# A change to a kernel

A Trainium2 kernel in Tile. Each change is traced through the code before it is run; then its result is given, and at the end why.

## The inputs

From the reference program:

~~~python
D_MODEL = 1024
BATCH = 1
SEQ = 2048
DEPTH = 2
GRID_W = 64
CTX_LEN = 256
HEAD_DIM = 64
BLOCK_Q = 128
ROPE_THETA = 10000.0
EPS = 1e-6
NEG_INF = -1e30
A_HEADS = 8
A_KV_HEADS = 2
B_HEADS = 8
NA_ROWS = 8
NA_COLS = 16
C_HEADS = 4
D_HEADS = 8
D_KV_HEADS = 2
D_WINDOW = 128
MIX_EVEN = (A_HEADS + B_HEADS) * HEAD_DIM
MIX_ODD = C_HEADS * 2 * HEAD_DIM + D_HEADS * HEAD_DIM
EVEN_SPLITS = (A_HEADS * HEAD_DIM, A_KV_HEADS * HEAD_DIM, A_KV_HEADS * HEAD_DIM,
               B_HEADS * HEAD_DIM, B_HEADS * HEAD_DIM, B_HEADS * HEAD_DIM, MIX_EVEN)
ODD_SPLITS = (C_HEADS * 2 * HEAD_DIM, C_HEADS * 2 * HEAD_DIM, C_HEADS * 2 * HEAD_DIM,
              D_HEADS * HEAD_DIM, D_KV_HEADS * HEAD_DIM, D_KV_HEADS * HEAD_DIM, MIX_ODD)
IN_EVEN = sum(EVEN_SPLITS)
IN_ODD = sum(ODD_SPLITS)
N_EVEN = (DEPTH + 1) // 2
N_ODD = DEPTH // 2
SCALE = HEAD_DIM ** -0.5
kernel_name = 'hybrid_prefix_dit_block'
_drawn_inputs = setup_inputs
def setup_inputs(seed: int = 0) -> dict:
    key = jax.random.key(seed)
    ks = jax.random.split(key, 17)
    f32 = jnp.float32
    def nrm(k, shape, s):
        return jax.random.normal(k, shape, f32) * s
    return {
        'x': nrm(ks[0], (BATCH, SEQ, D_MODEL), 1.0),
        'c': nrm(ks[1], (BATCH, D_MODEL), 1.0),
        'ctx': nrm(ks[2], (BATCH, CTX_LEN, D_MODEL), 1.0),
        'c_ctx': nrm(ks[3], (D_MODEL,), 1.0),
        'w_mod': nrm(ks[4], (DEPTH, D_MODEL, 3 * D_MODEL), 0.5 * D_MODEL ** -0.5),
        'b_mod': nrm(ks[5], (DEPTH, 3 * D_MODEL), 0.02),
        'w_in_even': nrm(ks[6], (N_EVEN, D_MODEL, IN_EVEN), D_MODEL ** -0.5),
        'w_out_even': nrm(ks[7], (N_EVEN, MIX_EVEN, D_MODEL), MIX_EVEN ** -0.5),
        'a_q_norm': 1.0 + nrm(ks[8], (N_EVEN, HEAD_DIM), 0.02),
        'a_k_norm': 1.0 + nrm(ks[9], (N_EVEN, HEAD_DIM), 0.02),
        'b_rpb': nrm(ks[10], (N_EVEN, B_HEADS, 2 * NA_ROWS - 1, 2 * NA_COLS - 1), 0.1),
        'w_in_odd': nrm(ks[11], (N_ODD, D_MODEL, IN_ODD), D_MODEL ** -0.5),
        'w_out_odd': nrm(ks[12], (N_ODD, MIX_ODD, D_MODEL), MIX_ODD ** -0.5),
        'c_lambda': nrm(ks[13], (N_ODD, 4, HEAD_DIM), 0.1),
        'c_subln': 1.0 + nrm(ks[14], (N_ODD, 2 * HEAD_DIM), 0.02),
        'd_sinks': nrm(ks[15], (N_ODD, D_HEADS), 0.5),
        'final_norm': 1.0 + nrm(ks[16], (D_MODEL,), 0.02),
    }
def setup_inputs(seed=0):
    import zlib
    import numpy as np
    out = dict(_drawn_inputs(seed))
    spreads = {}
    factors = {'ctx': 3.459,
     'b_mod': 4.96,
     'a_q_norm': 8.0,
     'a_k_norm': 8.0,
     'b_rpb': 42.059,
     'c_lambda': 8.0,
     'c_subln': 37.469,
     'd_sinks': 64.0,
     'final_norm': 8.107}
    for name, (base, spread) in spreads.items():
        noise = np.random.default_rng([zlib.crc32(name.encode()), seed]).standard_normal(out[name].shape)
        drawn = base * np.exp(spread * noise) if base else spread * noise
        out[name] = jnp.asarray(drawn.astype(out[name].dtype))
    for name, factor in factors.items():
        out[name] = (out[name] * factor).astype(out[name].dtype)
    return out
~~~

## The kernel

This version passes the check below. Parts that the changes do not touch are left out, as marked.

~~~python
import math
from contextlib import ExitStack
import concourse.bass as bass
import concourse.tile as tile
from concourse import mybir
from concourse.masks import make_identity
F32 = mybir.dt.float32
F16 = mybir.dt.float16
AF = mybir.ActivationFunctionType
ALU = mybir.AluOpType
AX = mybir.AxisListType
PSUM = bass.MemoryType.PSUM
DRAM = bass.MemoryType.DRAM
P = 128
DM = 1024
NLAT = 2048
NCTX = 256
NTOK = NLAT + NCTX
NT = NTOK // P
NPAIR = NT // 2
HD = 64
NIN = 3328
EPS = 1e-6
# ... lines 24 to 26 left out
LAM0 = 0.8 - 0.6 * math.exp(-0.3)
PIECES = [(0, 1024), (1024, 1024), (2048, 256)]
class Build:
# ... lines 30 to 39 left out
    paced = ((0, 8), (1, 4))
    mbufs = 4
    lead = 1
    hbufs = 4
    earlyA = 1000
    mp0 = 9
    mrate = 3
# ... lines 47 to 55 stand in the diff
    pin = False
    boost = 60
    pbufs = 3
    lvec = ()
    def __init__(self, ctx, nc, tc, I, out):
        self.ctx, self.nc, self.tc, self.I, self.out = ctx, nc, tc, I, out
        self.flip = 0
        self.consts()
    def pool(self, stack, name, bufs=1, space=None, side="left"):
        kw = {} if space is None else {"space": space}
        if space is None:
            kw["side"] = side
        if space != DRAM:
            kw["reuse_waits"] = "tile"
        return stack.enter_context(self.tc.tile_pool(name=name, bufs=bufs, **kw))
    def mm(self, out, l, r, s=True, e=True, skip=False):
        return self.nc.tensor.matmul(out=out, lhsT=l, rhs=r, start=s, stop=e, skip_group_check=skip)
    def consts(self):
        nc, I = self.nc, self.I
        cp = self.cp = self.pool(self.ctx, "const")
        dp = self.dp = self.pool(self.ctx, "scratch", space=DRAM)
        self.idf = cp.tile([P, P], F32, name="idf")
# ... lines 78 to 80 left out
        self.ones = cp.tile([P, P], F32, name="ones")
        nc.vector.memset(self.ones, 1.0)
        self.sel = cp.tile([P, 4], F32, name="sel")
# ... lines 84 to 86 left out
        self.mhalf = cp.tile([P, 32], F32, name="mhalf")
        nc.vector.memset(self.mhalf, -0.5)
        self.lnp = cp.tile([P, 1], F32, name="lnp")
        nc.vector.memset(self.lnp, LNP)
        self.mod = [cp.tile([P, 24, 2], F32, name=f"mod{l}") for l in range(2)]
        self.sc = [cp.tile([P, 2, 8], F32, name=f"sc{l}") for l in range(2)]
# ... lines 93 to 100 stand in the diff
        self.G = [dp.tile([NTOK, DM], F32, name=f"G{l}") for l in range(2)]
        self.y = [dp.tile([NTOK, DM], F32, name=f"y{l}") for l in range(2)]
        self.x1 = [dp.tile([256, DM], F32, name=f"x1_{p}") for p in range(NPAIR)]
    def small(self, name, w=1):
        return self.smp.tile([P, w], F32, name=name, tag=f"s{w}_{name}")
    def powm(self, out, in_, w):
        self.nc.gpsimd.tensor_tensor(out=out, in0=in_, in1=self.mhalf[:, :w], op=ALU.pow)
    def cvecs(self, sp):
        nc, I = self.nc, self.I
        cc = sp.tile([16, P], F32, name="cc")
        nc.sync.dma_start(out=cc[0:8], in_=I["c"].rearrange("o (k p) -> (o k) p", p=P))
        nc.sync.dma_start(out=cc[8:16], in_=I["c_ctx"].rearrange("(k p) -> k p", p=P))
# ... lines 113 to 116 left out
        ps = self.ptr.tile([P, 512], F32, name="ptr")
# ... lines 118 to 126 left out
    def mod_cols(self, l, j, wp, on_pe):
        nc = self.nc
        wt = wp.tile([P, 8, 256], F32, name="wmod")
# ... lines 130 to 148 left out
        ps = pool[0].tile([P, 512], F32, name=pool[1])
# ... lines 150 to 157 left out
        bias = self.bT[:, 24 * l + 2 * j:24 * l + 2 * j + 2].unsqueeze(2).broadcast_to([P, 2, 2])
# ... lines 159 to 172 left out
        rs = self.small("hrs")
# ... lines 174 to 178 left out
    def norm_from_sum(self, part, norm, rnorm, pool="ptr"):
        nc = self.nc
        ps = getattr(self, pool).tile([P, 512], F32, name=pool)
# ... lines 182 to 186 left out
    def rows(self, src, p, t):
        return src[(2 * p + t) * P:(2 * p + t + 1) * P, :]
    def src_rows(self, l, p, t):
        if l:
            return self.x1[p][t * P:(t + 1) * P, :]
        if p < NPAIR - 1:
            return self.I["x"][0, (2 * p + t) * P:(2 * p + t + 1) * P, :]
        return self.I["ctx"][0, t * P:(t + 1) * P, :]
# ... lines 195 to 203 left out
        ss = self.small("ss", 2) if n == 1 else self.small("ss4", 4)
# ... lines 205 to 218 left out
        rs = self.small("xrs", 2)
# ... lines 220 to 229 left out
                ps2 = self.pS.tile([P, 1024], F32, name="pS")
            ps = ps2[:, kk * 512:kk * 512 + 512] if kk < 2 else self.pT.tile([P, 512], F32, name="pT")
# ... lines 232 to 254 left out
        st = self.wst.tile([P, 8, ncol], F32, name="wst")
        self.wload = nc.sync.dma_start(out=st, in_=src.rearrange("(k p) j -> p k j", p=P))
        tiles = [wp.tile([P, 2, ncol], F16, name=f"{tag}", tag=tag) for _ in range(8)]
# ... lines 258 to 263 left out
        rs = self.small("wrs")
# ... lines 265 to 271 left out
        self.F[key] = norm
        return tiles
    def project(self, hT, W, pin):
        ps = self.pmm.tile([P, 512], F32, name="pmm")
# ... lines 276 to 302 left out
        C = self.rope_c[:, 2 * p:2 * p + 2].unsqueeze(2).broadcast_to([P, 2, nh, HD])
# ... lines 304 to 317 left out
        src = ps[:, :].rearrange("p (t x) -> p t x", t=2)[:, :, :nh * HD].rearrange("p t (h d) -> p t h d", d=HD)
        if rope and p < NPAIR - 1:
            src = self.rope(src, p, nh, nc.vector, nc.vector)[:, :, :nh]
        HL = self.tp.tile([P, 2, 4, 2, HD], F16, name="HL")
# ... lines 322 to 326 left out
        for sv, hv, lv in views:
# ... lines 328 to 331 left out
        src = ps[:, :].rearrange("p (t x) -> p t x", t=2)[:, :, :nh * HD].rearrange("p t (h d) -> p t h d", d=HD)
# ... lines 333 to 339 left out
        rs = self.small("rsq", 8)
# ... lines 341 to 349 left out
        HL = self.tp.tile([P, 2, 4, 2, HD], F16, name="HL")
        nc.scalar.copy(out=HL[:, :, :nh, 0], in_=xr)
# ... lines 352 to 371 left out
        src = ps[:, :].rearrange("p (t x) -> p t x", t=2)[:, :, c0:c0 + nh * d].rearrange("p t (h d) -> p h t d", d=d)
# ... lines 373 to 389 left out
    def col(self, name, w=1):
        return self.cp.tile([P, w], F32, name=name)
    def hf(self, l, key, c, name, extra=None):
        nc = self.nc
        t = self.col(name)
        nc.vector.tensor_scalar(out=t, in0=self.F[key], scalar1=self.hn[l], scalar2=c, op0=ALU.mult, op1=ALU.mult)
        if extra is not None:
            nc.vector.tensor_tensor(out=t, in0=t, in1=extra, op=ALU.mult)
        return t
    def pv(self, O, H, L, v, first, last, skip=False):
# ... lines 400 to 402 left out
    def t_block(self, Q, qs, segs, parts, tiles, nadd, add, esc, out, sink=None):
        nc = self.nc
        n = len(tiles)
        S = self.pS.tile([P, 1024], F32, name="pS")
# ... lines 407 to 409 left out
        for j, (c, w, bias) in enumerate(parts):
# ... lines 411 to 438 left out
        a, c0 = nadd * P, 0
        for part in (tiles[:min(nadd, 4)], tiles[min(nadd, 4):]):
            if not part:
                continue
            T = self.pT.tile([P, 512], F32, name="pT")
# ... lines 444 to 456 left out
        H = self.ap.tile([P, 896], F16, name="Ph", bufs=3)
        L = self.ap.tile([P, 896], F16, name="Pl", bufs=3)
        nc.scalar.copy(out=H[:, :n * P], in_=Sb[:, :n * P])
        nc.gpsimd.tensor_tensor(out=L[:, :n * P], in0=Sb[:, :n * P], in1=H[:, :n * P], op=ALU.subtract)
        yield
        O = self.pO.tile([P, 512], F32, name="pO")
# ... lines 463 to 552 left out
    def b_head(self, h, esc, esc8):
        nc = self.nc
        K = self.load_kq(0, 18 + h, "K")
        Q = self.load_kq(0, 10 + h, "Q")
        V = self.load_v(self.v64[0], 2 + h)
        UE, UI, VE, VI = self.b_bias(h, esc8)
        yb = self.yp.tile([P, NT, HD], F32, name="yb")
        cs, ct = self.segs(K, NLAT, 0, 256), self.tiles(K, V, (16, 17))
# ... lines 561 to 606 left out
        K, V = KV
        h = 4 * g + hq
        Q = self.load_kq(1, 16 + h, "Q")
# ... lines 610 to 627 left out
        def turn():
            if len(q) >= 1 and q[-1]:
                next(q[-1][0])
            if len(q) >= 2 and q[-2]:
                next(q[-2][0])
            yield True
            if len(q) >= self.depth:
                b = q.pop(0)
                if b:
                    for _ in b[0]:
                        pass
                    for f in b[1]:
                        f()
                yield True
        for blk, after in blocks:
# ... lines 643 to 665 left out
            mx = self.smf.tile([P, 5], F32, name="mx")
            for j in range(5):
                c, n = j * 512, min(512, NTOK - j * 512)
                ps = self.pM.tile([P, 512], F32, name="pM")
# ... lines 670 to 679 left out
        pz = self.pM.tile([P, 512], F32, name="pM")
# ... lines 681 to 689 left out
        S = self.pSs[1].tile([P, 1024], F32, name="pS")
        for j, kt in enumerate(kts):
# ... lines 692 to 696 left out
        H = self.wp.tile([P, 1024], F16, name="H", bufs=self.lag + 2)
        L = self.wp.tile([P, 1024], F16, name="L", bufs=self.lag + 2)
        nc.scalar.copy(out=H[:, :n], in_=Pm[:, :n])
        eng = nc.vector if g in self.lvec else nc.gpsimd
        eng.tensor_tensor(out=L[:, :n], in0=Pm[:, :n], in1=H[:, :n], op=ALU.subtract)
        return kts, H, L
    def r_values(self, kts, H, L, Ov, V, d):
        for j, kt in enumerate(kts):
# ... lines 705 to 727 left out
        def values():
            u, g, args, V = pend.pop(0)
            if g == 0:
                o = self.pO.tile([P, 512], F32, name="pO")
                self.Ov = o.rearrange("p (t x) -> p t x", t=2)
            self.r_values(*args, self.Ov, V, d)
            if g == 4:
                with self.tc.high_priority(offset=self.boost):
                    finish(u, self.Ov)
# ... lines 737 to 766 left out
            return self.pM.tile([P, 512], F32, name="pM")
        return self.pX.tile([P, 512], F32, name="pX")
    def out_pair(self, l, p, y2, W, gate, ks=range(8), src=None, xos=None, dst=None, base=0, maxima=None):
        nc = self.nc
        ks = list(ks)
        c0, c1 = (ks[0] - base) * P, (ks[-1] + 1 - base) * P
# ... lines 773 to 824 left out
        self.xos = out
# ... lines 826 to 828 left out
        ss = self.small("fss")
        nc.scalar.activation(out=junk, in_=xo, func=AF.Square, accum_out=ss)
        nc.vector.tensor_scalar(out=ss, in0=ss, scalar1=1.0 / DM, scalar2=EPS, op0=ALU.mult, op1=ALU.add)
        rs = self.small("frs")
# ... lines 833 to 835 left out
    def bcast(self, src, n, name, pool):
        t = pool.tile([P, n], F32, name=name)
        self.nc.sync.dma_start(out=t, in_=bass.AP(tensor=src.tensor, offset=src.offset, ap=[[0, P], [1, n]]))
        return t
    def layer_front(self, l, stack):
        nc, I = self.nc, self.I
# ... lines 842 to 855 left out
        xns, W = {}, None
# ... lines 857 to 878 left out
        for ci, (name, c0) in enumerate(chunks):
# ... lines 880 to 944 left out
            if ci == (2 if l == 0 else 0):
                mods.drain()
# ... lines 947 to 969 left out
        self.wst = self.pool(s, f"wst{l}", 1)
# ... lines 971 to 979 left out
        side = ("left", "right")[l]
# ... lines 981 to 988 left out
    def esc(self, name, l, kq, kk):
        nc = self.nc
        e = self.hf(l, kq, 0.125 * 2.0 ** -30, f"esc_{name}", self.F[kk])
        nc.vector.tensor_tensor(out=e, in0=e, in1=self.hn[l], op=ALU.mult)
        n = self.col(f"nesc_{name}")
        nc.vector.tensor_scalar(out=n, in0=e, scalar1=T15, scalar2=None, op0=ALU.mult)
        r = self.col(f"resc_{name}")
        nc.vector.reciprocal(out=r, in_=n)
        nc.vector.tensor_scalar(out=r, in0=r, scalar1=-1.0, scalar2=None, op0=ALU.mult)
        return e, None, r, n
# ... lines 999 to 1011 left out
        for _ in attn:
            pass
    def dense_kv(self, l, unit, vsrc, h, pool, w, tag):
        nc = self.nc
        KH = pool.tile([P, NTOK], F16, name=f"KH{tag}")
        KL = pool.tile([65, NTOK], F16, name=f"KL{tag}")
        nc.sync.dma_start(out=KH[0:64], in_=self.qk[l][unit, 0:64])
        nc.sync.dma_start(out=KH[64:128], in_=self.qk[l][unit, 0:64])
        nc.sync.dma_start(out=KL[0:64], in_=self.qk[l][unit, 64:128])
        nc.gpsimd.memset(KL[64:65], T15)
        if vsrc is None:
            return KH, KL
        V = pool.tile([P, NT, w], F16, name=f"V{tag}")
        nc.sync.dma_start(out=V, in_=vsrc[h])
        return KH, KL, V
    def layer0(self):
        nc, I = self.nc, self.I
        with ExitStack() as s:
# ... lines 1030 to 1072 left out
            def attn():
                self.attn_pools(0, s)
                self.bp = self.pool(s, "bias")
                self.cxp = self.pool(s, "cx", 2)
                self.mask_e = self.bp.tile([P, 2, 64], F32, name="mask_e")
                nc.sync.dma_start(out=self.mask_e, in_=I["mask_e"])
                self.b_tables()
                yield True
                yield from self.pipeline(blocks())
            self.interleave(self.layer_front(0, s), attn(), done, "vb0", self.rate0)
# ... lines 1083 to 1093 stand in the diff
            def prep():
                with ExitStack() as s2:
                    self.wst = self.pool(s2, "wstA", 2)
                    yield from self.out_weights(0, wo)
                for a in range(2):
                    gates[a] = yield from self.gate_row(0, a, wo, f"gate0{a}")
            filler.add(prep())
            def x0(p):
                return lambda t: self.src_rows(0, p, t)
            def x1(p):
                return lambda t: self.src_rows(1, p, t)
            def context():
                yc = [self.yp.tile([P, DM], F32, name=f"ya{t}") for t in range(2)]
# ... lines 1107 to 1112 left out
            def front(u):
                return self.r_front(0, u[1], u[0], kvs(u[1] // 4)[0])
            def back(u):
                qb, h = u
                if h == 0:
                    ya = [self.yp.tile([P, DM], F32, name=f"ya{t}") for t in range(2)]
                    cur[qb] = ya
                    for t in range(2):
                        gl = self.gp.tile([P, DM], F32, name=f"gl{t}")
# ... lines 1122 to 1127 left out
                    for t in range(2):
                        nc.vector.memset(ams[qb][t][:, 3:4], 1e-30)
                        nc.vector.tensor_reduce(out=ams[qb][t][:, 2:3], in_=ya[t][:, 512:1024], op=ALU.max, axis=AX.X,
                                                apply_absolute_value=True)
                return kvs(h // 4) + (self.escA,)
            def finish(u, O):
# ... lines 1134 to 1145 left out
                if h == 7 and qb == 7:
                    filler.drain()
# ... lines 1148 to 1156 left out
            filler.drain()
# ... lines 1158 to 1163 left out
    def out_src(self, l, k, n=1):
        return self.I["w_out_even" if l == 0 else "w_out_odd"][0][k * P:(k + n) * P]
    def out_norm(self, l):
# ... lines 1167 to 1169 left out
            t = self.wst.tile([P, 8, 256], F32, name="wst").rearrange("p k j -> p (k j)").rearrange("p (k j) -> p k j", k=2)
# ... lines 1171 to 1177 left out
        rs = self.small("wrs")
        self.F[f"wo{l}"] = self.col(f"F_wo{l}")
        self.norm_from_sum(s1, self.F[f"wo{l}"], rs)
        self.wsc = self.col(f"wsc_wo{l}")
        nc.vector.tensor_scalar(out=self.wsc, in0=rs, scalar1=T15, scalar2=None, op0=ALU.mult)
        self.gsc = self.col(f"gsc{l}")
        nc.vector.tensor_scalar(out=self.gsc, in0=self.F[f"wo{l}"], scalar1=2.0 ** -29, scalar2=None, op0=ALU.mult)
        yield
    def out_weights(self, l, wo):
        nc = self.nc
        self.W = [wo.tile([P, 2, DM], F16, name=f"wo{k}") for k in range(8)]
        for k in range(8):
            t = self.wst.tile([P, DM], F32, name="wst")
            nc.sync.dma_start(out=t, in_=self.out_src(l, k))
            i = nc.scalar.activation(out=self.W[k][:, 0], in_=t, func=AF.Copy, scale=self.wsc)
            j = nc.vector.scalar_tensor_tensor(out=self.W[k][:, 1], in0=t, scalar=self.wsc, in1=self.W[k][:, 0],
                                               op0=ALU.mult, op1=ALU.subtract)
            self.tc.keep_in_program_order(i)
            self.tc.keep_in_program_order(j)
            yield
    def gate_row(self, l, which, pool, name):
        nc = self.nc
        g = pool.tile([P, DM], F32, name=name)
        for hf in range(2):
            ps = self.pX.tile([P, 512], F32, name="pX")
            for k in range(4):
                c = self.mod[l][:, 16 + hf * 4 + k, which:which + 1]
                self.mm(ps[:, k * P:(k + 1) * P], c.broadcast_to([P, P]), self.idf)
# ... lines 1206 to 1233 stand in the diff
        self.zi = 0
        return wo, kv
    def layer1(self):
        nc, I = self.nc, self.I
        with ExitStack() as s:
            self.front_pools(1, s)
            self.sub = self.bcast(I["c_subln"], 128, "subln", self.cp)
            nc.vector.tensor_scalar(out=self.sub, in0=self.sub, scalar1=(1.0 - LAM0) * math.sqrt(P), scalar2=None, op0=ALU.mult)
            done = set()
            def blocks():
                for g in range(2):
                    assert f"qd{g}" in done
                    e = self.esc(f"d{g}", 1, f"1qd{g}", "1kvd")
                    K, V = self.load_kq(1, 24 + g, "K"), self.load_v(self.v64[1], g)
                    for hq in range(4):
                        yield from self.d_head(g, hq, (K, V), e)
            def attn():
# ... lines 1251 to 1253 left out
                nc.sync.dma_start(out=self.mask_d, in_=I["mask_d"])
                self.sinks = self.bcast(I["d_sinks"], 8, "sinks", bp)
                self.mask_t = self.kp.tile([P, 256], F32, name="mask_t")
                nc.sync.dma_start(out=self.mask_t, in_=I["mask_t"])
                yield True
                yield from self.pipeline(blocks())
            self.interleave(self.layer_front(1, s), attn(), done, "qd0", self.rate1)
# ... lines 1261 to 1368 stand in the diff
    def add(self, g):
        self.q.append(g)
    def step(self):
        while self.q:
            try:
                next(self.q[0])
                return
            except StopIteration:
                self.q.pop(0)
    def drain(self):
        while self.q:
            self.step()
def dit_block(nc, tc, I, out, upto=9, dbg=None):
# ... lines 1382 to 1391 left out
def position_tables():
# ... lines 1393 to 1396 left out
    ar = (t // 64).astype(f)[:, None] * inv
    ac = (t % 64).astype(f)[:, None] * inv
    rc = np.concatenate([np.cos(ar), np.cos(ar), np.cos(ac), np.cos(ac)], 1).astype(f)
    rs = np.concatenate([-np.sin(ar), np.sin(ar), -np.sin(ac), np.sin(ac)], 1).astype(f)
    lay = lambda a: np.ascontiguousarray(a.reshape(16, P, HD).transpose(1, 0, 2))
    c = np.arange(64)
    c0 = np.clip(c - 8, 0, 48)
    kc = np.arange(64)
# ... lines 1405 to 1420 left out
    I = {n: nc.dram_tensor(n, a.shape, mybir.dt.from_np(a.dtype), kind="ExternalInput").ap() for n, a in arrays.items()}
# ... lines 1422 to 1426 left out
~~~

## The check

Each version is built for the chip and then run in the instruction-level simulator with its race detector on. The run must end, and the outputs must be finite and agree with the reference within bounds. A version can fail by a data race, a semaphore race, a deadlock, NaN or inf, wrong values, a read of memory that it has not written, or a refusal by the build. The simulator fills memory that was never written with NaN and refuses most reads of bytes that still belong to an earlier tile. Tile gives a tile its slot at its first write; tiles of one tag take their slots in the order in which the code first writes them, while other ready work may be reordered; a deadlock over slots is found when the kernel is built.

## Change 1, to the kernel above

~~~diff
--- before.py
+++ after.py
@@ -47,9 +47,6 @@
     xat = 3
     wat = 3
     dvec = ()
-    rateC = 0.55
-    rateE = 2.0
-    rateF = 3.6
     cxh = 7
     order0 = "qb0 kb0 vb0 qb1 kb1 vb1 qa0 z2 qa1 kva z3 z0 z1"
     lag = 3
@@ -93,8 +90,10 @@
         self.sh = [cp.tile([P, 2, 8], F32, name=f"sh{l}") for l in range(2)]
         self.hn = [cp.tile([P, 1], F32, name=f"hn{l}") for l in range(2)]
         self.F = {}
-        self.rope_c = cp.tile([P, 16, HD], F32, name="rope_c")
-        self.rope_s = cp.tile([P, 16, HD], F32, name="rope_s")
+        self.rs = ExitStack()
+        rp = self.pool(self.rs, "rope")
+        self.rope_c = rp.tile([P, 16, HD], F32, name="rope_c")
+        self.rope_s = rp.tile([P, 16, HD], F32, name="rope_s")
         self.qk = [dp.tile([26 if l else 26, P, NTOK], F16, name=f"qk{l}") for l in range(2)]
         self.v64 = [dp.tile([10 if l == 0 else 2, P, NT, 129], F16, name=f"v64_{l}") for l in range(2)]
         self.vC = dp.tile([4, P, NT, 257], F16, name="vC")
@@ -1083,11 +1082,11 @@
         if self.upto == 1:
             return
         with ExitStack() as s:
-            wo, kv = self.back_pools("A", s)
+            wo, kv = self.back_pools(s)
             K = {}
             def kvs(g):
                 if g not in K:
-                    K[g] = self.dense_kv(0, 8 + g, self.v64[0], g, kv[0], 129, g)
+                    K[g] = self.dense_kv(0, 8 + g, self.v64[0], g, kv, 129, g)
                 return K[g]
             filler = Filler()
             gates = [None, None]
@@ -1206,28 +1205,22 @@
             nc.scalar.activation(out=g[:, hf * 512:(hf + 1) * 512], in_=ps, func=AF.Copy, scale=self.gsc)
             yield
         return g
-    def back_pools(self, tag, s):
-        nc, q = self.nc, {}
-        for n in (("M", "S0", "S1"), ("S1", "M", "S0"))[tag == "C"]:
-            q[n] = self.pool(s, f"p{n}{tag}", 2 if n == "M" else 1, PSUM)
-        self.pM, self.pSs = q["M"], [q["S0"], q["S1"]]
-        self.pX = self.pool(s, f"pX{tag}", 1, PSUM)
-        self.pO = self.pool(s, f"pO{tag}", 1, PSUM)
-        wo = self.pool(s, f"wo{tag}")
-        self.op = self.pool(s, f"o{tag}", 2)
-        if tag == "A":
-            self.smp = self.pool(s, f"sm{tag}", 6)
-        self.yp = self.pool(s, f"y{tag}", 2)
-        self.gp = self.pool(s, f"g{tag}", 2)
-        self.qp = self.pool(s, f"q{tag}", 4, side="right")
-        zp = self.pool(s, f"z{tag}", side="right")
-        self.smf = self.pool(s, f"smf{tag}", 6, side="right")
-        if tag == "C":
-            self.smp = self.pool(s, f"sm{tag}", 6, side="right")
-        kv = [self.pool(s, f"kv{tag}", side="right")]
-        self.wp = self.pool(s, f"wk{tag}", 3, side="right")
-        if tag == "C":
-            kv.append(self.pool(s, f"kv{tag}2", side="right"))
+    def back_pools(self, s):
+        nc = self.nc
+        self.pM = self.pool(s, "pMA", 2, PSUM)
+        self.pSs = [self.pool(s, f"pS{i}A", 1, PSUM) for i in range(2)]
+        self.pX = self.pool(s, "pXA", 1, PSUM)
+        self.pO = self.pool(s, "pOA", 1, PSUM)
+        wo = self.pool(s, "woA")
+        self.op = self.pool(s, "oA", 2)
+        self.smp = self.pool(s, "smA", 6)
+        self.yp = self.pool(s, "yA", 2)
+        self.gp = self.pool(s, "gA", 2)
+        self.qp = self.pool(s, "qA", 4, side="right")
+        zp = self.pool(s, "zA", side="right")
+        self.smf = self.pool(s, "smfA", 6, side="right")
+        kv = self.pool(s, "kvA", side="right")
+        self.wp = self.pool(s, "wkA", 3, side="right")
         self.Z = [zp.tile([P, 65], F16, name=f"Z{i}") for i in range(4)]
         for z in self.Z:
             nc.gpsimd.memset(z, 0.0)
@@ -1261,108 +1254,399 @@
         if self.upto == 3:
             return
         with ExitStack() as s:
-            wo, kv = self.back_pools("C", s)
-            lv = self.bcast(I["c_lambda"], 256, "lv", self.cp)
-            lp = self.small("lp", 2)
-            pr = self.cp.tile([P, 2, 64], F32, name="lpr")
-            lv4 = lv.rearrange("p (a b d) -> p a b d", a=2, b=2)
-            nc.vector.tensor_tensor(out=pr, in0=lv4[:, :, 0], in1=lv4[:, :, 1], op=ALU.mult)
-            nc.vector.tensor_reduce(out=lp, in_=pr, op=ALU.add, axis=AX.X)
-            le = self.small("le", 2)
-            nc.scalar.activation(out=le, in_=lp, func=AF.Exp)
-            lam = self.col("lam")
-            nc.vector.tensor_tensor(out=lam, in0=le[:, 1:2], in1=le[:, 0:1], op=ALU.subtract)
-            nc.vector.tensor_scalar(out=lam, in0=lam, scalar1=-LAM0, scalar2=None, op0=ALU.add)
-            epc = []
+            self.rs.close()
+            DiffAttention(self, s).run()
+class Pinned:
+    def __init__(self, tc, eng):
+        self.tc, self.eng = tc, eng
+    def __getattr__(self, name):
+        f = getattr(self.eng, name)
+        def g(*args, **kw):
+            return self.tc.keep_in_program_order(f(*args, **kw))
+        return g
+class DiffAttention:
+    W0, W1 = 1024, 1280
+    CH = ((0, 0, 1024), (1, 0, 768), (1, 768, 1280))
+    START = 8
+    def __init__(self, b, s):
+        self.b, self.tc, self.I = b, b.tc, b.I
+        nc = self.nc = b.nc
+        self.pe, self.dve, self.act, self.pl, self.sp = (Pinned(b.tc, e) for e in
+                                                         (nc.tensor, nc.vector, nc.scalar, nc.gpsimd, nc.sync))
+        pool = lambda *a, **k: b.pool(s, *a, **k)
+        self.pSa = pool("pSaC", 1, PSUM)
+        self.pSb = pool("pSbC", 1, PSUM)
+        self.pTr = pool("pTrC", 1, PSUM)
+        b.pX = self.pX = pool("pXC", 1, PSUM)
+        self.pO = pool("pOC", 1, PSUM)
+        self.wo = pool("woC")
+        self.op = pool("oC", 2)
+        self.smp = b.smp = pool("smC", 6, side="right")
+        self.qp = pool("qC", 4, side="right")
+        self.kv = [pool(f"kvC{i}", side="right") for i in range(2)]
+        self.wp = pool("wkC", 2, side="right")
+        b.wst = pool("wstC", 2)
+        self.consts()
+    def small(self, name, w=1):
+        return self.b.small(name, w)
+    def mm(self, out, l, r, start, stop):
+        self.pe.matmul(out=out, lhsT=l, rhs=r, start=start, stop=stop)
+    def consts(self):
+        nc, I, b = self.nc, self.I, self.b
+        lv = b.bcast(I["c_lambda"], 256, "lv", b.cp)
+        lp = self.small("lp", 2)
+        pr = b.cp.tile([P, 2, 64], F32, name="lpr")
+        lv4 = lv.rearrange("p (a b d) -> p a b d", a=2, b=2)
+        nc.vector.tensor_tensor(out=pr, in0=lv4[:, :, 0], in1=lv4[:, :, 1], op=ALU.mult)
+        nc.vector.tensor_reduce(out=lp, in_=pr, op=ALU.add, axis=AX.X)
+        le = self.small("le", 2)
+        nc.scalar.activation(out=le, in_=lp, func=AF.Exp)
+        self.nlam = b.col("nlam")
+        nc.vector.tensor_tensor(out=self.nlam, in0=le[:, 1:2], in1=le[:, 0:1], op=ALU.subtract)
+        nc.vector.tensor_scalar(out=self.nlam, in0=self.nlam, scalar1=-LAM0, scalar2=None, op0=ALU.add)
+        self.sh0 = b.col("csh0")
+        nc.vector.tensor_reduce(out=self.sh0, in_=lp, op=ALU.max, axis=AX.X)
+        nc.vector.tensor_scalar(out=self.sh0, in0=self.sh0, scalar1=0.0, scalar2=-1.0, op0=ALU.max, op1=ALU.mult)
+        nc.vector.tensor_scalar(out=self.sh0, in0=self.sh0, scalar1=math.log(8.0), scalar2=None, op0=ALU.add)
+        self.epc, self.escs = [], []
+        for i in range(2):
+            t = b.hf(1, f"1vc{i}", 2.0 ** -15, f"isv{i}")
+            nc.vector.reciprocal(out=t, in_=t)
+            e = b.col(f"epc{i}")
+            nc.vector.tensor_scalar(out=e, in0=t, scalar1=math.sqrt(P * EPS), scalar2=None, op0=ALU.mult)
+            self.epc.append(e)
+            e = b.hf(1, f"1qc{i}", 0.125 * 2.0 ** -30, f"esc_c{i}", b.F[f"1kc{i}"])
+            nc.vector.tensor_tensor(out=e, in0=e, in1=b.hn[1], op=ALU.mult)
+            n = b.col(f"nesc_c{i}")
+            nc.vector.tensor_scalar(out=n, in0=e, scalar1=-1.0, scalar2=None, op0=ALU.mult)
+            self.escs.append((e, n))
+        self.fn = b.bcast(I["final_norm"], DM, "fn", self.wo)
+        nc.vector.tensor_scalar(out=b.gsc, in0=b.gsc, scalar1=2.0 ** 14, scalar2=None, op0=ALU.mult)
+        self.x2 = [b.dp.tile([256, DM], F32, name=f"x2_{p}") for p in range(8)]
+    def keys(self, h):
+        r = {}
+        for m in (1, 0):
+            K = []
+            for part, n in ((slice(0, 64), "H"), (slice(64, 128), "L")):
+                t = self.kv[h % 2].tile([P, NTOK], F16, name=f"K{n}{m}")
+                for i in range(2):
+                    self.nc.sync.dma_start(out=t[64 * i:64 * i + 64], in_=self.b.qk[1][8 + 2 * h + m, part])
+                K.append(t)
+            r[m] = K
+        self.K[h] = r
+    def vals(self, h):
+        V = self.wp.tile([P, NT, 257], F16, name=f"V{h % 2}", bufs=1)
+        self.nc.sync.dma_start(out=V, in_=self.b.vC[h])
+        self.V[h] = V
+    def queries(self, n):
+        if n < 64:
+            h, qt = self.units[n]
+            for m in (1, 0):
+                q = self.qp.tile([P, P], F16, name=f"Q{m}")
+                self.nc.sync.dma_start(out=q, in_=self.b.qk[1][2 * h + m, :, qt * P:(qt + 1) * P])
+                self.Q[m, n] = q
+    def scores(self, s, i):
+        if s >= 128:
+            return
+        n, m = s // 2, 1 - s % 2
+        w = (self.W0, self.W1)[i]
+        S = (self.pSa, self.pSb)[i].tile([P, (1024, 1536)[i]], F32, name=("pSa", "pSb")[i])
+        self.S[s, i] = S
+        KH, KL = self.K[self.units[n][0]][m]
+        for c in range(0, w, 512):
+            x = min(512, w - c)
+            k = slice(i * self.W0 + c, i * self.W0 + c + x)
+            self.mm(S[:, c:c + x], self.Q[m, n], KH[:, k], True, False)
+            self.mm(S[:, c:c + x], self.Q[m, n], KL[:, k], False, True)
+    def maxima(self, s, i):
+        if s >= 128:
+            return
+        if i == 0:
+            self.mx[s] = self.small("mx", 2)
+        mx = self.mx[s]
+        self.dve.tensor_reduce(out=mx[:, i:i + 1], in_=self.S[s, i][:, :(self.W0, self.W1)[i]], op=ALU.max, axis=AX.X)
+        if i == 1:
+            nesc = self.escs[self.units[s // 2][0] // 2][1]
+            nb = self.nb[s] = self.small("cnb")
+            self.dve.tensor_scalar(out=nb, in0=mx[:, 0:1], scalar1=mx[:, 1:2], scalar2=nesc, op0=ALU.max, op1=ALU.mult)
+            if s % 2:
+                self.dve.tensor_scalar(out=nb, in0=nb, scalar1=self.sh0, scalar2=None, op0=ALU.add)
+            del self.mx[s]
+    def exps(self, s, i):
+        if s >= 128:
+            return
+        n, m = s // 2, 1 - s % 2
+        w = (self.W0, self.W1)[i]
+        if i == 0:
+            self.ss[m, n] = self.small(f"cs{m}", 2)
+        E = self.E[m, n, i] = self.wp.tile([P, w], F32, name=f"E{m}{i}", bufs=1 if (m, i) == (0, 0) else 2)
+        self.act.activation(out=E, in_=self.S.pop((s, i))[:, :w], func=AF.Exp, scale=self.escs[self.units[n][0] // 2][0],
+                            bias=self.nb[s], accum_out=self.ss[m, n][:, i:i + 1])
+    def ratio(self, s):
+        n = s // 2
+        if s >= 128:
+            return
+        if s % 2 == 0:
+            r, ss = self.small("cr"), self.ss[1, n]
+            self.dve.tensor_scalar(out=r, in0=ss[:, 0:1], scalar1=ss[:, 1:2], scalar2=None, op0=ALU.add)
+            self.dve.reciprocal(out=r, in_=r)
+            self.pl.tensor_scalar(out=r, in0=r, scalar1=self.nlam, scalar2=None, op0=ALU.mult)
+            self.r[n] = r
+        else:
+            rho, ss = self.small("rho"), self.ss[0, n]
+            self.dve.tensor_scalar(out=rho, in0=ss[:, 0:1], scalar1=ss[:, 1:2], scalar2=self.r.pop(n), op0=ALU.add, op1=ALU.mult)
+            self.rho[n] = rho
+    def combine(self, n, c):
+        if not 0 <= n < 64:
+            return
+        i, c0, c1 = self.CH[c]
+        E1, E0 = self.E[1, n, i], self.E[0, n, i]
+        self.dve.scalar_tensor_tensor(out=E1[:, c0:c1], in0=E1[:, c0:c1], scalar=self.rho[n], in1=E0[:, c0:c1],
+                                      op0=ALU.mult, op1=ALU.add)
+    def halves(self, n, c):
+        if not 0 <= n < 64:
+            return
+        if c == 0:
+            self.HL[n] = [self.wp.tile([P, NT, P], F16, name=x) for x in ("HT", "LT")]
+        i, c0, c1 = self.CH[c]
+        D = self.E[1, n, i][:, c0:c1]
+        k0 = (i * self.W0 + c0) // P
+        H = self.wp.tile([P, 1024], F16, name="H")
+        L = self.wp.tile([P, 1024], F16, name="L")
+        w = c1 - c0
+        self.act.copy(out=H[:, :w], in_=D)
+        self.pl.tensor_tensor(out=L[:, :w], in0=D, in1=H[:, :w], op=ALU.subtract)
+        for x, t in zip((H, L), self.HL[n]):
+            self.sp.dma_start_transpose(out=t[:, k0:k0 + w // P], in_=x[:, :w])
+    def turn(self, n):
+        if not 0 <= n < 64:
+            return
+        i, c0, c1 = self.CH[2]
+        D = self.E[1, n, i]
+        ps = self.tr[n] = self.pTr.tile([P, 512], F32, name="pTr")
+        for j in range(4):
+            self.pe.transpose(out=ps[:, j * P:(j + 1) * P], in_=D[:, c0 + j * P:c0 + (j + 1) * P], identity=self.b.idf)
+    def turned(self, n, i):
+        if not 0 <= n < 64:
+            return
+        HT, LT = self.HL[n]
+        pv = self.tr[n].rearrange("p (k x) -> p k x", x=P)
+        if i == 0:
+            self.act.copy(out=HT[:, 14:18], in_=pv)
+        else:
+            self.dve.tensor_tensor(out=LT[:, 14:18], in0=pv, in1=HT[:, 14:18], op=ALU.subtract)
+            del self.tr[n]
+    def values(self, n, k0, k1):
+        if not 0 <= n < 64:
+            return
+        if k0 == 0:
+            self.O[n] = self.pO.tile([P, 512], F32, name="pO")[:, 0:P]
+        O, (HT, LT), V = self.O[n], self.HL[n], self.V[self.units[n][0]]
+        for kt in range(k0, k1):
+            self.mm(O, HT[:, kt], V[:, kt, P:2 * P], kt == 0, False)
+            self.mm(O, HT[:, kt], V[:, kt, 0:P], False, False)
+            self.mm(O, LT[:, kt], V[:, kt, P:2 * P], False, kt == NT - 1)
+    def tail(self, n, i):
+        if not 0 <= n < 64:
+            return
+        h, qt = self.units[n]
+        if i == 0:
+            y = self.yc[n] = self.wp.tile([P, P], F32, name="yc")
+            self.act.copy(out=y, in_=self.O.pop(n))
+        elif i == 1:
+            y = self.yc[n]
+            ss, sg, rs = self.small("css"), self.small("csg"), self.small("crs")
+            jk = self.wp.tile([P, P], F32, name="cj", bufs=1)
+            self.act.activation(out=jk, in_=y, func=AF.Square, accum_out=ss)
+            s0 = self.ss[0, n]
+            self.pl.tensor_scalar(out=sg, in0=s0[:, 0:1], scalar1=s0[:, 1:2], scalar2=self.epc[h // 2], op0=ALU.add, op1=ALU.mult)
+            self.pl.tensor_tensor(out=sg, in0=sg, in1=sg, op=ALU.mult)
+            self.pl.tensor_tensor(out=ss, in0=ss, in1=sg, op=ALU.add)
+            self.pl.tensor_tensor(out=rs, in0=ss, in1=self.b.mhalf[:, :1], op=ALU.pow)
+            self.rs[n] = rs
+        else:
+            y = self.yc.pop(n)
+            self.act.activation(out=y, in_=y, func=AF.Copy, scale=self.rs.pop(n))
+            self.sp.dma_start(out=self.b.y[1][qt * P:(qt + 1) * P, h * P:(h + 1) * P], in_=y)
+    def part(self, s, x):
+        if (s - x) % 4 or s - x < self.START:
+            return
+        j = (s - x) // 4
+        d = s - x < 76
+        j = (s - x - self.START) // 4 if d else (s - x - 76) // 4
+        if j >= 16 or j < 0:
+            return
+        return self.parts.setdefault((d, j), {}), d, j
+    def p_load(self, s):
+        p = self.part(s + 2, 0)
+        if p:
+            p, d, j = p
+            c = slice(512, 1024) if d else slice(0, 512)
+            rows = slice(j * P, (j + 1) * P)
+            p["y"] = self.op.tile([P, 512], F32, name="py")
+            p["g"] = self.op.tile([P, 512], F32, name="pg", bufs=1)
+            p["x"] = self.op.tile([P, DM], F32, name="px")
+            self.sp.dma_start(out=p["y"], in_=self.b.y[1][rows, c])
+            self.sp.dma_start(out=p["g"], in_=self.b.G[1][rows, c])
+            self.sp.dma_start(out=p["x"], in_=self.b.src_rows(1, j // 2, j % 2) if d else self.x2[j // 2][j % 2 * P:j % 2 * P + P, :])
+    def p_gate(self, s):
+        p = self.part(s + 1, 0)
+        if p:
+            p = p[0]
+            self.pl.tensor_tensor(out=p["y"], in0=p["y"], in1=p.pop("g"), op=ALU.mult)
+    def p_max(self, s):
+        p = self.part(s, 0)
+        if p:
+            p = p[0]
+            p["am"], p["ar"] = self.small("am"), self.small("ar")
+            self.dve.tensor_reduce(out=p["am"], in_=p["y"], op=ALU.max, axis=AX.X, apply_absolute_value=True)
+            self.dve.tensor_scalar(out=p["am"], in0=p["am"], scalar1=1e-30, scalar2=2.0 ** -14, op0=ALU.max, op1=ALU.mult)
+            self.dve.reciprocal(out=p["ar"], in_=p["am"])
+    def p_halves(self, s):
+        p = self.part(s, 0)
+        if p:
+            p = p[0]
+            H = self.op.tile([P, 512], F16, name="pH", bufs=1)
+            L = self.op.tile([P, 512], F16, name="pL", bufs=1)
+            p["T"] = self.op.tile([P, 2, 4, P], F16, name="pT")
+            self.act.activation(out=p["y"], in_=p["y"], func=AF.Copy, scale=p["ar"])
+            self.act.copy(out=H, in_=p["y"])
+            self.pl.tensor_tensor(out=L, in0=p["y"], in1=H, op=ALU.subtract)
+            self.sp.dma_start_transpose(out=p["T"][:, 0], in_=H)
+            p["L"] = L
+    def p_turn(self, s):
+        p = self.part(s, 1)
+        if p:
+            self.sp.dma_start_transpose(out=p[0]["T"][:, 1], in_=p[0].pop("L"))
+    def p_mm(self, s, ks):
+        for hf in range(2):
+            p = self.part(s, 2 + 2 * hf)
+            if not p:
+                continue
+            p, d, j = p
+            if ks[0] == 0:
+                p["ps"] = self.pX.tile([P, 512], F32, name="pX")
+            cs = slice(hf * 512, (hf + 1) * 512)
+            for k in ks:
+                W, T = self.b.W[k + 4 * d], p["T"]
+                self.mm(p["ps"], T[:, 0, k], W[:, 0, cs], k == 0, False)
+                self.mm(p["ps"], T[:, 0, k], W[:, 1, cs], False, False)
+                self.mm(p["ps"], T[:, 1, k], W[:, 0, cs], False, k == 3)
+    def p_add(self, s):
+        for hf in range(2):
+            p = self.part(s, 3 + 2 * hf)
+            if not p:
+                continue
+            p, d, j = p
+            cs = slice(hf * 512, (hf + 1) * 512)
+            t = self.op.tile([P, 512], F32, name="pt")
+            self.dve.scalar_tensor_tensor(out=t, in0=p.pop("ps"), scalar=p["am"], in1=self.gate[:, cs], op0=ALU.mult, op1=ALU.mult)
+            self.pl.tensor_tensor(out=p["x"][:, cs], in0=p["x"][:, cs], in1=t, op=ALU.add)
+            if hf and d:
+                self.sp.dma_start(out=self.x2[j // 2][j % 2 * P:j % 2 * P + P, :], in_=p["x"])
+    def p_norm(self, s):
+        p = self.part(s, 6)
+        if p and not p[1]:
+            p = p[0]
+            jk = self.op.tile([P, DM], F16, name="pj", bufs=1)
+            ss, rs = self.small("fss"), self.small("frs")
+            self.act.activation(out=jk, in_=p["x"], func=AF.Square, accum_out=ss)
+            self.pl.tensor_scalar(out=ss, in0=ss, scalar1=1.0 / DM, scalar2=EPS, op0=ALU.mult, op1=ALU.add)
+            self.pl.tensor_tensor(out=rs, in0=ss, in1=self.b.mhalf[:, :1], op=ALU.pow)
+            p["rs"] = rs
+        p = self.part(s, 7)
+        if p and not p[1]:
+            p, d, j = p
+            self.act.activation(out=p["x"], in_=p["x"], func=AF.Copy, scale=p["rs"])
+            self.pl.tensor_tensor(out=p["x"], in0=p["x"], in1=self.fn, op=ALU.mult)
+            self.sp.dma_start(out=self.b.out[0, j * P:(j + 1) * P, :], in_=p["x"])
+    def weights(self, s):
+        b = self.b
+        if s == 0:
+            b.W = [self.wo.tile([P, 2, DM], F16, name=f"wo{k}") for k in range(8)]
+            self.gate = self.wo.tile([P, DM], F32, name="gate1")
+            self.wt = {}
+        for k in ((0, 1) if s == 0 else (s + 1,)):
+            if k < 8:
+                self.wt[k] = b.wst.tile([P, DM], F32, name="wst")
+                self.sp.dma_start(out=self.wt[k], in_=b.out_src(1, (k + 4) % 8))
+        if 1 <= s < 9:
+            k = (s - 1 + 4) % 8
+            t = self.wt.pop(s - 1)
+            self.act.activation(out=b.W[k][:, 0], in_=t, func=AF.Copy, scale=b.wsc)
+            self.dve.scalar_tensor_tensor(out=b.W[k][:, 1], in0=t, scalar=b.wsc, in1=b.W[k][:, 0], op0=ALU.mult, op1=ALU.subtract)
+    def gates(self, s):
+        if s in (2, 4):
+            hf = s // 2 - 1
+            ps = self.pX.tile([P, 512], F32, name="pX")
+            for k in range(4):
+                c = self.b.mod[1][:, 16 + hf * 4 + k, 0:1]
+                self.mm(ps[:, k * P:(k + 1) * P], c.broadcast_to([P, P]), self.b.idf, True, True)
+            self.gps = ps
+        if s in (3, 5):
+            hf = s // 2 - 1
+            self.act.activation(out=self.gate[:, hf * 512:(hf + 1) * 512], in_=self.gps, func=AF.Copy, scale=self.b.gsc)
+    def run(self):
+        self.units = [(h, qt) for h in range(2) for qt in range(16)] + [(h, qt) for qt in range(16) for h in (2, 3)]
+        self.K, self.V, self.Q, self.S, self.E, self.HL, self.O = {}, {}, {}, {}, {}, {}, {}
+        self.mx, self.nb, self.ss, self.r, self.rho, self.tr, self.yc, self.rs, self.parts = ({} for _ in range(9))
+        self.keys(0)
+        for n in range(3):
+            self.queries(n)
+        self.vals(0)
+        with self.tc.high_priority(offset=1000):
             for i in range(2):
-                t = self.hf(1, f"1vc{i}", 2.0 ** -15, f"isv{i}")
-                nc.vector.reciprocal(out=t, in_=t)
-                e = self.col(f"epc{i}")
-                nc.vector.tensor_scalar(out=e, in0=t, scalar1=t, scalar2=P * EPS, op0=ALU.mult, op1=ALU.mult)
-                epc.append(e)
-            escs = [self.esc(f"c{i}", 1, f"1qc{i}", f"1kc{i}") for i in range(2)]
-            K = {}
-            def kvs(h):
-                if h not in K:
-                    K[h] = [self.dense_kv(1, 8 + 2 * h + m, None, 0, kv[h % 2], 0, m) for m in range(2)]
-                    V = kv[h % 2].tile([P, NT, 257], F16, name="V")
-                    nc.sync.dma_start(out=V, in_=self.vC[h])
-                    K[h].append(V)
-                return K[h]
-            filler = Filler()
-            gate = [None]
-            def prep():
-                self.fn = self.bcast(I["final_norm"], DM, "fn", wo)
-                with ExitStack() as s2:
-                    self.wst = self.pool(s2, "wstC", 2)
-                    yield from self.out_weights(1, wo)
-                gate[0] = yield from self.gate_row(1, 0, wo, "gate1")
-            filler.add(prep())
-            o0s = {}
-            lasty = []
-            def front(u):
-                h, qb, m = u
-                return self.r_front(1, 2 * h + m, qb, kvs(h)[m][0])
-            def back(u):
-                h, qb, m = u
-                ks = kvs(h)
-                return ks[m] + (ks[2], escs[h // 2])
-            def finish(u, O):
-                h, qb, m = u
-                r = self.small("r", 2)
-                nc.vector.reciprocal(out=r, in_=O[:, :, 128])
-                if m == 1:
-                    o0 = self.wp.tile([P, 2, P], F32, name="o0")
-                    for t in range(2):
-                        nc.vector.tensor_scalar(out=o0[:, t], in0=O[:, t, 0:128], scalar1=r[:, t:t + 1], scalar2=lam,
-                                                op0=ALU.mult, op1=ALU.mult)
-                    o0s[0] = o0
-                    return
-                o0 = o0s[0]
-                yc = self.wp.tile([P, 2, P], F32, name="yc")
-                ss = self.small("css", 2)
-                jk = self.wp.tile([P, P], F16, name="cj")
-                for t in range(2):
-                    nc.vector.scalar_tensor_tensor(out=yc[:, t], in0=O[:, t, 0:128], scalar=r[:, t:t + 1],
-                                                   in1=o0[:, t], op0=ALU.mult, op1=ALU.add)
-                    nc.scalar.activation(out=jk, in_=yc[:, t], func=AF.Square, accum_out=ss[:, t:t + 1])
-                nc.gpsimd.tensor_scalar(out=ss, in0=ss, scalar1=epc[h // 2], scalar2=None, op0=ALU.add)
-                rs = self.small("crs", 2)
-                self.powm(rs, ss, 2)
-                if h == 3 and qb == 7:
-                    filler.drain()
-                    ys, gl = lasty
-                    for t in range(2):
-                        nc.vector.scalar_tensor_tensor(out=ys[t][:, 384:512], in0=yc[:, t], scalar=rs[:, t:t + 1],
-                                                       in1=gl[t][:, 384:512], op0=ALU.mult, op1=ALU.mult)
-                    filler.add(self.out_pair(1, qb, ys, self.W, lambda: gate[0], range(3, 4), None, self.xos, "out"))
-                    return
-                for t in range(2):
-                    nc.scalar.activation(out=yc[:, t], in_=yc[:, t], func=AF.Copy, scale=rs[:, t:t + 1])
-                nc.sync.dma_start(out=self.y[1][qb * 256:(qb + 1) * 256, h * P:(h + 1) * P]
-                                  .rearrange("(t q) d -> q t d", t=2), in_=yc)
-                if h == 3:
-                    filler.add(part(qb, 0, 4, lambda t: self.x2[qb][t * P:(t + 1) * P, :], "out"))
-                if h == 3 and qb == 6:
-                    filler.add(part(7, 0, 3, lambda t: self.x2[7][t * P:(t + 1) * P, :], None))
-            def part(qb, k0, k1, src, dst):
-                c = slice(k0 // 4 * 512, k0 // 4 * 512 + 512)
-                n = (k1 - k0) * P
-                ys = [self.yp.tile([P, 512], F32, name=f"ya{t}") for t in range(2)]
-                gl = [self.gp.tile([P, 512], F32, name=f"gl{t}") for t in range(2)]
-                for t in range(2):
-                    nc.sync.dma_start(out=ys[t][:, :n], in_=self.rows(self.y[1], qb, t)[:, k0 * P:k1 * P])
-                    nc.sync.dma_start(out=gl[t], in_=self.rows(self.G[1], qb, t)[:, c])
-                    nc.gpsimd.tensor_tensor(out=ys[t][:, :n], in0=ys[t][:, :n], in1=gl[t][:, :n], op=ALU.mult)
-                lasty[:] = [ys, gl]
-                yield from self.out_pair(1, qb, ys, self.W, lambda: gate[0], range(k0, k1), src, None, dst, k0 // 4 * 4)
-            self.x2 = [self.dp.tile([256, DM], F32, name=f"x2_{p}") for p in range(8)]
-            for qb in range(8):
-                filler.add(part(qb, 4, 8, lambda t, qb=qb: self.src_rows(1, qb, t),
-                                lambda t, qb=qb: self.x2[qb][t * P:(t + 1) * P, :]))
-            self.r_phase([(h, qb, m) for h in range(4) for qb in range(8) for m in (1, 0)], front, back, finish, 128,
-                         ((filler, lambda n: self.rateC if n < 48 else self.rateE if n < 62 else self.rateF),))
-            filler.drain()
+                self.scores(0, i)
+                self.maxima(0, i)
+        for s in range(150):
+            n, odd = s // 2, s % 2
+            if s < 128 and not odd:
+                self.queries(n + 3)
+                if n == 4:
+                    self.keys(1)
+                if n == 8:
+                    self.vals(1)
+                if n in (18, 32):
+                    self.keys(2 + n // 32)
+                if n in (20, 34):
+                    self.vals(2 + n // 33)
+            self.exps(s, 0)
+            self.scores(s + 1, 0)
+            self.exps(s, 1)
+            self.p_load(s)
+            self.weights(s)
+            if not odd:
+                self.combine(n - 1, 0)
+                self.p_max(s)
+                self.turned(n - 2, 0)
+                self.tail(n - 3, 0)
+                self.halves(n - 1, 0)
+                self.tail(n - 3, 1)
+                self.p_halves(s)
+                self.p_mm(s, (0,))
+            else:
+                self.combine(n - 1, 1)
+                self.combine(n - 1, 2)
+                self.p_add(s)
+                self.tail(n - 3, 2)
+                self.halves(n - 1, 1)
+                self.p_turn(s)
+                self.values(n - 2, 6, 10)
+            self.p_gate(s)
+            self.p_norm(s)
+            self.gates(s)
+            self.maxima(s + 1, 0)
+            self.scores(s + 1, 1)
+            self.ratio(s)
+            if not odd:
+                self.turned(n - 2, 1)
+            self.maxima(s + 1, 1)
+            if not odd:
+                self.p_mm(s, (1, 2, 3))
+                self.values(n - 2, 0, 6)
+            else:
+                self.values(n - 2, 10, 18)
+                self.turn(n - 1)
 class Filler:
     def __init__(self):
         self.q = []
~~~

### Trace

1. The hunks in diff order.
- `rateC`, `rateE`, `rateF` are dropped.
- `rope_c` and `rope_s` (4 KiB each) move from the const pool into pool "rope" on stack `self.rs`.
- Layer 0 takes `kv` instead of `kv[0]`.
- `back_pools` keeps only the "A" form.
- With the rope pool closed first, layer 1's head-C phase becomes `DiffAttention`. It has new PSUM pools pSaC, pSbC, pTrC, pXC and pOC, new SBUF pools woC, oC, smC, qC, kvC0/1, wkC and wstC, and a 150-step schedule. Almost all of its per-step instructions go through `Pinned`, which calls `keep_in_program_order`.

2. PSUM. pSa is [128,1024] fp32, 2 banks. pSb is [128,1536], 3 banks. pTr, pX and pO take one each. The sum is 8 of the 8 banks that the Trainium skill (PSUM page) gives. Score chunks are 512 and 512 for W0, and 512, 512 and 256 for W1, so each matmul stays in one bank. It fits.

3. Rope pool. Its readers are the projections of the layer fronts. `self.rs.close()` comes after the front's stack has closed, with const opened earlier. No printed line of `DiffAttention` reads `rope_c`. Layer 0's `back_pools(s)` returns `kv` as one pool, and `dense_kv` gets it as `kv`, so names agree.

4. SBUF. Per partition: woC 40960 bytes, oC 26624, wstC 8192, qC 2048, kvC 36864, and wkC 18504+32768+18432+8192+1024+512 = 79432. These sum to 194120. The const and small tiles come on top, and many const lines are left out, so the total cannot be formed against about 208 KiB. No finding here.

5. Arithmetic. Q holds 64 H rows over 64 L rows. KH and KL are each doubled over 128 rows, so the two matmuls give (QH+QL)·(KH+KL). `rho` is sum0·nlam/sum1, and E1·rho+E0 is sum0·(P0+nlam·P1). With `sh0` the fp16 magnitude is bounded by about 2304·8·1.36 = 25000, under fp16 overflow. `epc` times sum0, squared, matches the unnormalised epsilon. The factor 2^14 on `gsc` cancels 2^-14 in `am`. All consistent.

6. Unit rings, for unit n.
- E10 (2 slots) is written at step 2n and last read at 2n+3 or earlier. The next user of that slot, n+2, writes at 2n+4.
- E00 (1 slot) is written at 2n+1 and read by `combine(n, 0)` at 2n+2. The next write is at 2n+3.
- HT/LT (2 slots) are last read at 2n+5, and n+2 writes at 2n+6.
- pTr is written at 2n+3 and read at 2n+4. pO is read by `tail(n, 0)` at 2n+6, ahead of the next `values` in that step.
- K of head 2 loads at n=18, after head 0's scores ended. V of head 3 loads at n=34, step 68, after values of unit 31 at step 67.

All close in program order.

7. `wst` (2 slots). At step 1 the SP load of k=2 needs the slot of k=0, whose readers on ACT and DVE are coded a few lines later. Does that cycle? Those readers sit on other queues and need only load 0 and earlier work of ACT and DVE, none of which needs load 2. It closes.

8. Part schedule, D half. `part` gives j = (s-x-8)//4 for s-x = 8..68. `p_load` runs at step 6+4j. `px` has the pool's 2 slots (`self.op = pool("oC", 2)`, no `bufs=` on `px`). Its last use in this half is the SP store to `x2` in `p_add` with x=5, at step 13+4j. Part j+2 loads at step 14+4j. For j=0: load at 6, store at 13, and j=2 loads at 14. The store precedes the reload on SP, so this half closes. The last D part, j=15, loads at 66 and stores at 73.

9. Part schedule, C half. j = (s-x-76)//4, and `p_load` runs at step 74+4j: 74 for j=0, 78 for j=1, 82 for j=2. Are the C heads written by then? Row block j ends with unit 33+2j, whose `tail(n, 2)` is at step 73+4j, one step before the load, so the DRAM data is coded in time.

10. Is `px` free in the C half? It lives longer than in the D half, because `p_norm` follows. `part(s, 6)` runs the Square on `p["x"]` at step 82+4j. `part(s, 7)` runs the Copy, the multiply by `self.fn`, and `self.sp.dma_start(out=self.b.out[0, j * P:(j + 1) * P, :], in_=p["x"])` at step 83+4j. For j=0 that store is at step 83. For j=1 it is at 87.

Step 82: `p_load` calls `part(84, 0)`; 84 is a multiple of 4 and not below 76, so j=2. It makes `p["x"] = self.op.tile([P, DM], F32, name="px")` and fills it with `self.sp.dma_start`. Both slots are then held, by j=0 (until 83) and j=1 (until 87). D parts 14 and 15 have gone, but the tag has only two slots.

11. Can the store of j=0 go ahead of the load of j=2? Both are made through `self.sp`, a `Pinned` around `nc.sync`, so each is passed to `keep_in_program_order`. In program order on SP, the j=2 load (step 82) comes before the j=0 store (step 83). The load cannot get a slot until the tile of j=0 is released, which needs all its accessors, the store among them. The store stands behind the load on the same queue. That is a cycle of two instructions that no other engine can break.

Could an unpinned schedule escape? Yes, but neither instruction is unpinned. Even the step-82 Square of j=0 stands after `p_load` only in code; it runs on ACT and is not held by the load. The store alone closes the cycle.

12. Remaining tags of the parts. `py` (2 slots) is last used at x=0, before the load two parts later. `pg` (1) is read by `p_gate` one step after its load, and reloaded four steps on. `pT` (2) is last read at x=4, and rewritten at x=8. `pX` (1) is written at x=2 and 4 and read at x=3 and 5; the gates use it at steps 2 to 5, before the first part's matmul at step 10. `pt`, `am` and `frs` have slack. `pj`, `pH` and `pL` have one slot each, with readers done before the next part's write. None of these fails.

13. Weighing. The arithmetic, PSUM and unit rings close. The SBUF total stays unformed, and is the one thing that could refuse the build otherwise. The `px` ring in the C half fails independently of timing: two slots, a lifetime of 74+4j to 83+4j, and a reload of the slot at 82+4j on the same pinned queue. The cycle exists from j=2 onward, so a slot deadlock found at the build is forecast.

Verdict before the run: it deadlocks (chance of passing: 5 in 100).

### Result

The version deadlocked.

~~~text
DeadlockException: Deadlock detected!
Tile px_57058 (needed by I-57061, InstDMACopy from kernel.py::1265) is waiting for a slot of tag 'px' (without tag= or offset=, a tile's tag is its name) of pool 'oC' (bufs=2); all of that tag's slots are held by px_56398, px_56712.
Tile Q1_57576 (needed by I-57577, InstDMACopy from kernel.py::1346) is waiting for a slot of tag 'Q1' (without tag= or offset=, a tile's tag is its name) of pool 'qC' (bufs=4); all of that tag's slots are held by Q1_56866, Q1_57042, Q1_57221, Q1_57397.
Tile H_57246 (needed by I-57248, InstTensorCopy from kernel.py::1265) is waiting for a slot of tag 'H' (without tag= or offset=, a tile's tag is its name) of pool 'wkC' (bufs=2); all of that tag's slots are held by H_57068, H_57156.
Tile Q0_57578 (needed by I-57579, InstDMACopy from kernel.py::1346) is waiting for a slot of tag 'Q0' (without tag= or offset=, a tile's tag is its name) of pool 'qC' (bufs=4); all of that tag's slots are held by Q0_56868, Q0_57044, Q0_57223, Q0_57399.
If the tiles on a line above must be live at the same time, raise bufs= for their tag or give some of them another tag.
  line 1707, in kernel: with tile.TileContext(nc, schedule_with_timeline_sim=True) as tc:
~~~

## Trying a fix

Steps 10 and 11 of the trace found this fault. The message's `px_57058` is the load of C part 2 at step 82; `px_56398` and `px_56712` are parts 0 and 1. The waits of `H_57246`, `Q1_57576` and `Q0_57578` follow, with transposes held behind that load on SP.

~~~diff
--- before.py
+++ after.py
@@ -1486,7 +1486,10 @@
             p["y"] = self.op.tile([P, 512], F32, name="py")
             p["g"] = self.op.tile([P, 512], F32, name="pg", bufs=1)
-            p["x"] = self.op.tile([P, DM], F32, name="px")
             self.sp.dma_start(out=p["y"], in_=self.b.y[1][rows, c])
             self.sp.dma_start(out=p["g"], in_=self.b.G[1][rows, c])
+        p = self.part(s, 0)
+        if p:
+            p, d, j = p
+            p["x"] = self.op.tile([P, DM], F32, name="px")
             self.sp.dma_start(out=p["x"], in_=self.b.src_rows(1, j // 2, j % 2) if d else self.x2[j // 2][j % 2 * P:j % 2 * P + P, :])
     def p_gate(self, s):
~~~

The `px` load moves to step 76+4j in the C half. Part 2 then loads at step 84, behind part 0's store at 83, and `p_add` first needs it at 87. In the D half it loads at 8+4j, before `p_add` at 11+4j, with the slot's old store at 5+4j. No SBUF is added. What remains is a fault hidden behind the deadlock: a later ring, a race or wrong values. The other rings recount clean, so a pass is likely. Chance of passing: 83 in 100.

The patched version passed the check.

The run confirms that the deadlock is gone and that the rings, race checks and values pass with it; the patched version was not run on a chip. The patch cures the fault for the check and adds no order beyond moving one load. It gives up two steps of lead for the `px` load. A third `px` slot would be another place to mend, at 4096 bytes more per partition, untested here.

## Why change 1 failed

A tile's slot comes free only after its last accessor. Where the reload and that last accessor are held in code order on one queue, as by the pins here, the accessor must be coded first, or enough slots must stand between them. The rule comes from Tile's slot release and from the order that `Pinned` keeps.

Before the change, the printed loads of `part` were plain `nc.sync.dma_start` calls without the pin, so other ready work could be reordered around them. The final store stood in left-out lines.

On a chip. The build stops while the instructions are being ordered, so no program exists and nothing reaches a chip.

The trace in hindsight. Steps 9 to 11 decided it and hold. Step 8 rightly cleared the D half, where the store at 13+4j precedes the reload at 14+4j. Step 11 reads `keep_in_program_order` by its name, since its definition is not printed; the reported wait supports that reading. Step 3 rested partly on left-out lines of the layer front. The patched version shows that step 4's unformed space total fits, and that the rings of steps 6, 7 and 12 build and run.

To carry over. When a hand-written step schedule pins loads and stores to one queue, compare the step of each tag's reload with the step of the last access that frees its slot, separately for every phase, because a phase with a longer tail can outlive a ring that suffices elsewhere.
